# A change to a kernel

A Trainium2 kernel in Tile. Each change is traced through the code before it is run; then its result is given, and at the end why.

## The inputs

From the reference program:

~~~python
D_MODEL = 1024
BATCH = 1
SEQ = 1024
DEPTH = 2
MLA_HEADS = 8
QK_NOPE_DIM = 128
QK_ROPE_DIM = 64
V_HEAD_DIM = 128
Q_LORA_RANK = 384
KV_LORA_RANK = 256
ROPE_THETA = 10000.0
Q_BLOCK = 128
FOURIER_GROUPS = 4
FOURIER_GROUP_DIM = 128
FOURIER_WIDTH = FOURIER_GROUPS * FOURIER_GROUP_DIM
EVEN_IN_WIDTH = Q_LORA_RANK + KV_LORA_RANK + QK_ROPE_DIM + FOURIER_WIDTH
EVEN_MIX_WIDTH = MLA_HEADS * V_HEAD_DIM + FOURIER_WIDTH
SGU_CHUNK = 128
SGU_GROUPS = 8
SGU_WIDTH = 2 * D_MODEL
SGU_GROUP_DIM = SGU_WIDTH // SGU_GROUPS
D_FF = ((8 * D_MODEL + 3 * 256 - 1) // (3 * 256)) * 256
N_EVEN = (DEPTH + 1) // 2
N_ODD = DEPTH // 2
DN_ALPHA = (2 * DEPTH) ** 0.25
DN_BETA = (8 * DEPTH) ** -0.25
LN_EPS = 1e-5
RMS_EPS = 1e-6
kernel_name = "hybrid_mla_fnet_sgu_deepnorm_encoder"
_drawn_inputs = setup_inputs
def setup_inputs(seed: int = 0) -> dict:
    key = jax.random.key(seed)
    ks = jax.random.split(key, 24)
    def nrm(k, shape, scale):
        return jax.random.normal(k, shape, jnp.float32) * scale
    def gain(k, shape):
        return 1.0 + 0.02 * jax.random.normal(k, shape, jnp.float32)
    def small(k, shape):
        return 0.02 * jax.random.normal(k, shape, jnp.float32)
    E, O, L = N_EVEN, N_ODD, DEPTH
    return {
        "x": jax.random.normal(ks[0], (BATCH, SEQ, D_MODEL), jnp.float32),
        "even_w_in": nrm(ks[1], (E, D_MODEL, EVEN_IN_WIDTH), D_MODEL ** -0.5),
        "even_q_norm": gain(ks[2], (E, Q_LORA_RANK)),
        "even_w_uq": nrm(ks[3], (E, Q_LORA_RANK, MLA_HEADS * (QK_NOPE_DIM + QK_ROPE_DIM)), Q_LORA_RANK ** -0.5),
        "even_kv_norm": gain(ks[4], (E, KV_LORA_RANK)),
        "even_w_uk": nrm(ks[5], (E, KV_LORA_RANK, MLA_HEADS * QK_NOPE_DIM), KV_LORA_RANK ** -0.5),
        "even_w_uv": nrm(ks[6], (E, KV_LORA_RANK, MLA_HEADS * V_HEAD_DIM), KV_LORA_RANK ** -0.5 * DN_BETA),
        "even_w_out": nrm(ks[7], (E, EVEN_MIX_WIDTH, D_MODEL), EVEN_MIX_WIDTH ** -0.5 * DN_BETA),
        "odd_w_in": nrm(ks[8], (O, D_MODEL, 2 * SGU_WIDTH), D_MODEL ** -0.5),
        "odd_sgu_norm_g": gain(ks[9], (O, SGU_WIDTH)),
        "odd_sgu_norm_b": small(ks[10], (O, SGU_WIDTH)),
        "odd_w_spatial": nrm(ks[11], (O, SGU_GROUPS, SGU_CHUNK, SGU_CHUNK), SGU_CHUNK ** -0.5),
        "odd_b_spatial": gain(ks[12], (O, SGU_GROUPS, SGU_CHUNK)),
        "odd_w_out": nrm(ks[13], (O, SGU_WIDTH, D_MODEL), SGU_WIDTH ** -0.5 * DN_BETA),
        "mix_ln_g": gain(ks[14], (L, D_MODEL)),
        "mix_ln_b": small(ks[15], (L, D_MODEL)),
        "ffn_w_gate": nrm(ks[16], (L, D_MODEL, D_FF), D_MODEL ** -0.5),
        "ffn_w_up": nrm(ks[17], (L, D_MODEL, D_FF), D_MODEL ** -0.5 * DN_BETA),
        "ffn_w_down": nrm(ks[18], (L, D_FF, D_MODEL), D_FF ** -0.5 * DN_BETA),
        "ffn_ln_g": gain(ks[19], (L, D_MODEL)),
        "ffn_ln_b": small(ks[20], (L, D_MODEL)),
    }
def setup_inputs(seed=0):
    import zlib
    import numpy as np
    out = dict(_drawn_inputs(seed))
    spreads = {}
    factors = {'even_q_norm': 8.0,
     'even_w_uq': 5.425,
     'even_kv_norm': 8.0,
     'even_w_uk': 5.743,
     'even_w_uv': 4.923,
     'odd_sgu_norm_g': 8.0,
     'odd_sgu_norm_b': 8.0,
     'odd_b_spatial': 8.0}
    for name, (base, spread) in spreads.items():
        noise = np.random.default_rng([zlib.crc32(name.encode()), seed]).standard_normal(out[name].shape)
        drawn = base * np.exp(spread * noise) if base else spread * noise
        out[name] = __import__('jax').numpy.asarray(drawn.astype(out[name].dtype))
    for name, factor in factors.items():
        out[name] = (out[name] * factor).astype(out[name].dtype)
    return out
~~~

## The kernel

This version passes the check below. Parts that the changes do not touch are left out, as marked.

~~~python
import math
from contextlib import ExitStack
import numpy as np
import concourse.bass as bass
import concourse.tile as tile
from concourse import mybir
from concourse.masks import make_identity
F32 = mybir.dt.float32
F32R = mybir.dt.float32r
AF = mybir.ActivationFunctionType
ALU = mybir.AluOpType
AX = mybir.AxisListType
P = 128
D = 1024
S = 1024
NT = S // P
HEADS = 8
QL = 384
KVL = 256
NOPE = 128
ROPE = 64
FG = 4
FD = 128
DFF = 2816
SGU = 2048
# ... lines 26 to 31 stand in the diff
    ang = np.arange(S, dtype=np.float32)[:, None] * inv.astype(np.float32)[None, :]
    c, s = np.cos(ang).T, np.sin(ang).T
    rope_c = np.concatenate([c, c, c, c], 0).astype(np.float32)
    rope_s = np.concatenate([-s, s, -s, s], 0).astype(np.float32)
    n = np.arange(FD, dtype=np.int64)
    a = 2.0 * np.pi * ((n[:, None] * n[None, :]) % FD) / FD
    norm = 1.0 / math.sqrt(float(S) * FD)
    chan = np.concatenate([np.cos(a) * norm, np.sin(a) * norm], 1).astype(np.float32)
# ... lines 40 to 45 stand in the diff
        "t_rope_c": np.ascontiguousarray(rope_c),
        "t_rope_s": np.ascontiguousarray(rope_s),
        "t_chan": np.ascontiguousarray(chan),
# ... lines 49 to 54 stand in the diff
        self.tc, self.nc, self.a, self.out = tc, tc.nc, aps, out
        self.dump, self.upto = dump or {}, upto
        self.uid = 0
    def name(self, s):
        self.uid += 1
        return f"{s}{self.uid}"
    def pool(self, name, side, bufs=1):
        return self.tc.tile_pool(name=self.name(name), bufs=bufs, side=side, reuse_waits="tile")
    def sub(self, out, a, b):
        self.nc.vector.tensor_tensor(out, a, b, op=ALU.subtract)
    def split(self, hi, lo, src):
        self.nc.scalar.copy(hi, src)
        self.sub(lo, src, hi.bitcast(F32))
    def mm3(self, ps, l, r, start, stop):
        (lh, ll), (rh, rl) = l, r
        mm = self.nc.tensor.matmul
        mm(ps, lh, rh, start=start, stop=False)
        mm(ps, lh, rl, start=False, stop=False)
        mm(ps, ll, rh, start=False, stop=stop)
    def mm_bank(self, shape=(P, 512)):
# ... lines 75 to 91 stand in the diff
        self.wx, self.wcount = None, 0
    def more_weights(self, es, side):
        self.wx, self.wcount = es.enter_context(self.pool("wtx", side)), 0
    def wpair(self):
        pool, bufs = self.wp, self.wbufs[1]
        if self.wx is not None:
            self.wcount += 1
# ... lines 99 to 112 stand in the diff
        for k in range(8):
            nc.tensor.transpose(ps[:, k, :], src[:, k * P:(k + 1) * P], self.ident)
        hi, lo = xT[t // 4]
        c = slice((t % 4) * P, (t % 4 + 1) * P)
        self.split(hi[:, :, c], lo[:, :, c], ps)
    def xT_tiles(self, pool):
        return [tuple(pool.tile([P, 8, 512], F32R, tag=f"x{h}{b}", name=self.name("xT")) for h in "hl") for b in range(2)]
    def projT(self, ps, u, xT, tb, off=0, kn=8, width=P):
        hi, lo = u
        xh, xl = xT[tb]
        for k in range(kn):
            c = slice(off, off + width)
            self.mm3(ps, (hi[:, k, c], lo[:, k, c]), (xh[:, k, :], xl[:, k, :]), k == 0, k == kn - 1)
    def dstep(self, pages, units, first, post=None, after=None):
        nc = self.nc
        n = len(pages)
        for t in range(NT):
            for c in range(2):
                ps = self.mm_bank()
                tc_, cc = slice(t * P, (t + 1) * P), slice(c * 512, (c + 1) * 512)
                for i, ((ph, pl), (wh, wl)) in enumerate(zip(pages, units)):
                    self.mm3(ps, (ph[:, tc_], pl[:, tc_]), (wh[:, cc], wl[:, cc]), i == 0, i == n - 1)
                if first:
                    nc.vector.scalar_tensor_tensor(self.acc[t][:, cc], self.acc[t][:, cc], ALPHA, ps, ALU.mult, ALU.add)
                else:
# ... lines 138 to 149 stand in the diff
        self.nc.sync.dma_start(bt, b.partition_broadcast(P))
        return gt, bt
    def rstd_of(self, out, var, eps, mul=None):
        nc = self.nc
        n = out.shape[1]
        if mul is None:
            nc.vector.tensor_scalar(out, var, eps, None, op0=ALU.add)
# ... lines 157 to 163 stand in the diff
        rs = self.small.tile([P, 1], F32, tag="rs", name=self.name("rs"))
        for c in range(2):
# ... lines 166 to 173 stand in the diff
            self.ps = top.enter_context(tc.tile_pool(name="psum", bufs=2, space=bass.MemoryType.PSUM))
            dr = top.enter_context(tc.tile_pool(name="dram", bufs=1, space=bass.MemoryType.DRAM))
            cp = top.enter_context(self.pool("const", "left"))
            self.small = top.enter_context(self.pool("small", "left", bufs=4))
            self.ident = cp.tile([P, P], F32, name="ident")
            make_identity(nc, self.ident)
# ... lines 180 to 183 left out
            mix = [dr.tile([P, S], F32, name=f"mix{i}") for i in range(12)]
            xs = [dr.tile([P, D], F32, name=f"xs{i}") for i in range(NT)]
            self.even_front(mix)
            if self.upto <= 1:
                return
# ... lines 189 to 199 stand in the diff
                self.open_weights(top, 3, 4)
                vt = self.pool("vt", "left")
                vp = vt.__enter__()
                tpages = self.odd_front(xT2, vp)
            with ExitStack() as e2:
                self.more_weights(e2, "right")
                self.mlp_pools(e2, "right")
                for t in range(NT):
                    nc.sync.dma_start(self.acc[t], xs[t])
# ... lines 209 to 215 stand in the diff
    def dump_tiles(self, name, tiles):
        if name in self.dump:
            for i, t in enumerate(tiles):
                self.nc.sync.dma_start(self.dump[name][i * P:(i + 1) * P, :], t)
    def mlp_pools(self, es, side):
        self.hp = es.enter_context(self.pool("h", side, bufs=4))
        ap = es.enter_context(self.pool("acc", side))
        self.acc = [ap.tile([P, D], F32, name=self.name("acc")) for _ in range(NT)]
        self.gbp = es.enter_context(self.pool("gb", side))
        self.tp = es.enter_context(self.pool("mt", side, bufs=2))
    def hpair(self):
# ... lines 227 to 236 stand in the diff
            pair = lambda n: (cn.tile([P, S], F32R, name=n + "h"), cn.tile([P, S], F32R, name=n + "l"))
            cq = [pair(f"cq{i}") for i in range(3)]
            ckv = [pair(f"ckv{i}") for i in range(2)]
            kr = pair("kr")
            gq = cn.tile([P, 3], F32, name="gq")
            gkv = cn.tile([P, 2], F32, name="gkv")
            with ExitStack() as fs:
                fp = fs.enter_context(self.pool("fefo", "left"))
                fe = [fp.tile([P, 512], F32, name=f"fe{i}") for i in range(FG)]
                fo = [fp.tile([P, 512], F32, name=f"fo{i}") for i in range(FG)]
                f512 = fp.tile([P, FG], F32, name="f512")
                chan = fp.tile([P, 2, P], F32, name="chan")
# ... lines 249 to 292 stand in the diff
                        self.projT(ps1, u, xT, 1)
                        nc.scalar.copy(up, ps1)
                        rev = up[:, 511:0:-1]
                        nc.vector.tensor_tensor(fe[g][:, 1:512], ps0[:, 1:512], rev, op=ALU.add)
                        nc.vector.tensor_tensor(fo[g][:, 1:512], ps0[:, 1:512], rev, op=ALU.subtract)
# ... lines 298 to 300 left out
                    kv = self.rms(kvr, gkv, ckv, rp)
                    next(kv)
                    fold(0)
                    next(kv)
                    fold(1)
# ... lines 306 to 312 stand in the diff
                            self.projT(ps, u, xT, tb)
                            nc.scalar.copy(qr[i][:, tb * 512:(tb + 1) * 512], ps)
                    qn = self.rms(qr, gq, cq, rp)
# ... lines 316 to 320 left out
                self.fourier(fe, fo, f512, chan, mix)
            self.attention(cq, ckv, kr, rc, rs, mix)
    def rotate(self, pool, ps, c, s):
        nc = self.nc
        t = pool.tile([P, 512], F32, tag="rt", name=self.name("rt"))
        w = pool.tile([P, 512], F32, tag="rw", name=self.name("rw"))
        nc.scalar.copy(t, ps)
        for b in range(4):
            nc.sync.dma_start(w[b * 32:(b + 1) * 32, :], t[(b ^ 1) * 32:((b ^ 1) + 1) * 32, :])
        nc.gpsimd.tensor_tensor(t, t, c, op=ALU.mult)
        nc.gpsimd.tensor_tensor(w, w, s, op=ALU.mult)
        nc.vector.tensor_tensor(t, t, w, op=ALU.add)
        return t
    def rms(self, craw, gain, dst, rp):
        nc, n = self.nc, len(craw)
        sqs = []
        for tb in range(2):
# ... lines 338 to 349 left out
        pss = []
        for tb in range(2):
# ... lines 352 to 362 left out
    def fourier(self, fe, fo, f512, chan, mix):
        nc, a = self.nc, self.a
        with ExitStack() as es:
# ... lines 366 to 380 left out
            for k, src in ((0, fe), (1, fo)):
                for gr in range(FG):
                    ps = self.mm_bank((P, 4, P))
                    for st in range(4):
                        nc.tensor.matmul(ps[:, st, :], src[gr][:, st * P:(st + 1) * P], chan[:, k, :], start=True, stop=True)
                    c = slice(gr * P, (gr + 1) * P)
                    self.split(g[k][0][:, :, c], g[k][1][:, :, c], ps)
            ps = self.mm_bank()
            for gr in range(FG):
                nc.tensor.matmul(ps[0:1, gr * P:(gr + 1) * P], f512[:, gr:gr + 1], chan[:, 0, :], start=True, stop=True)
            self.split(gst[0], gst[1], ps[0:1, :])
            py = self.mm_bank((P, FG, 2))
            y512 = gp.tile([P, FG], F32, name="y512")
            asb = [gp.tile([P, 512], F32, name=self.name("asb")) for _ in range(FG)]
            for k in range(2):
# ... lines 396 to 409 stand in the diff
                        nc.tensor.matmul(acc[gr], gst[0][:, c], alt, start=False, stop=False)
                        nc.tensor.matmul(acc[gr], gst[1][:, c], alt, start=False, stop=True)
                        nc.scalar.copy(asb[gr], acc[gr])
                    for gr in range(FG):
                        c = slice(gr * P, (gr + 1) * P)
                        for st in range(4):
                            nc.tensor.matmul(py[:, gr, :], g[0][0][:, st, c], altc, start=st == 0, stop=False)
                            nc.tensor.matmul(py[:, gr, :], g[0][1][:, st, c], altc, start=False, stop=False)
                        nc.tensor.matmul(py[:, gr, :], gst[0][:, c], one, start=False, stop=False)
                        nc.tensor.matmul(py[:, gr, :], gst[1][:, c], one, start=False, stop=True)
                    nc.vector.tensor_copy(y512, py[:, :, 0])
                else:
                    for gr in range(FG):
                        y = gp.tile([P, S], F32, tag="yT", name=self.name("yT"), bufs=2)
                        self.sub(y[:, 0:512], asb[gr], acc[gr])
                        nc.vector.tensor_tensor(y[:, 1023:512:-1], asb[gr][:, 1:512], acc[gr][:, 1:512], op=ALU.add)
                        nc.vector.tensor_copy(y[:, 512:513], y512[:, gr:gr + 1])
# ... lines 427 to 455 stand in the diff
                    self.mm3(ps, (u[0][:, k, c], u[1][:, k, c]), (src[k][0][:, s], src[k][1][:, s]), k == 0, k == n - 1)
            def rope(hp, tb):
                d = st[hp]
                if tb == 0:
                    d["qs"] = [T([P, S], F32R, "qs", 3) for h in range(2)]
                s = slice(tb * 512, (tb + 1) * 512)
                ps = self.mm_bank()
                up(ps, d["ur"], 3, slice(0, P), cq, tb)
                rr = self.rotate(ap, ps, rc[:, s], rs[:, s])
                lo = T([P, 512], F32R, "rl")
                for h in range(2):
                    p = slice(h * 64, (h + 1) * 64)
                    qs = d["qs"][h]
                    self.split(qs[p, s], lo[p, :], rr[p, :])
                    o = slice((1 - h) * 64, (2 - h) * 64)
                    nc.sync.dma_start(qs.bitcast(F32)[o, s], lo.bitcast(F32)[p, :])
            def qk(hp, h, which, tb):
                d = st[hp]
                if tb == 0:
                    d[which, h] = tuple(T([P, S], F32R, f"{which}{x}{h}") for x in "hl")
                s = slice(tb * 512, (tb + 1) * 512)
                c = slice(h * P, (h + 1) * P)
                ps = self.mm_bank()
                if which == "q":
                    up(ps, d["un"], 3, c, cq, tb)
# ... lines 481 to 497 left out
            def scores(hp, h, qt):
# ... lines 499 to 503 left out
                for kb in range(2):
                    for i, (l, r) in enumerate(passes):
                        nc.tensor.matmul(sc[:, kb, :], l[:, s], r[:, kb * 512:(kb + 1) * 512], start=i == 0, stop=i == 4)
                nm = self.small.tile([P, 1], F32, tag="nm", name=self.name("nm"))
                den = self.small.tile([P, 1], F32, tag="den", name=self.name("den"))
                nc.vector.tensor_reduce(nm, sc, axis=AX.XY, op=ALU.max, negate=True)
                p = T([P, S], F32, "p", 2)
                nc.scalar.activation(p, sc.rearrange("p a b -> p (a b)"), AF.Exp, bias=nm, accum_out=den)
                nc.vector.reciprocal(den, den)
                nc.vector.tensor_scalar(p, p, den, None, op0=ALU.mult)
                d["p", h, qt] = p
            def turn(hp, h, qt):
                d = st[hp]
                if qt % 2 == 0:
                    d["pt"] = [tuple(T([P, 4, 256], F32R, f"pt{x}", 3) for x in "hl") for half in range(2)]
                p, pt = d.pop(("p", h, qt)), d["pt"]
                for half in range(2):
                    ps = self.mm_bank((P, 4, P))
                    for k in range(4):
                        kt = half * 4 + k
                        nc.tensor.transpose(ps[:, k, :], p[:, kt * P:(kt + 1) * P], self.ident)
                    o = slice((qt % 2) * P, (qt % 2 + 1) * P)
                    self.split(pt[half][0][:, :, o], pt[half][1][:, :, o], ps)
                if qt % 2 == 1:
# ... lines 528 to 544 stand in the diff
                return [lambda tb=tb, w=w: qk(hp, 1, w, tb) for w in "qk" for tb in range(2)]
            items = [(hp, h, qt) for hp in range(HEADS // 2) for h in range(2) for qt in range(NT)]
            weights(0)
# ... lines 548 to 550 left out
            for i in range(len(items) + 3):
                if i < len(items):
                    hp, h, qt = items[i]
                    if qt == 0 and h == 0:
                        side += back(hp)
                    if qt == 0 and h == 1 and hp + 1 < HEADS // 2:
                        weights(hp + 1)
                        side += front(hp + 1)
                    scores(hp, h, qt)
                    left = max(1, NT - 1 - qt)
                    for _ in range(-(-len(side) // left)):
                        side.pop(0)()
                if 1 <= i <= len(items):
                    turn(*items[i - 1])
                if i >= 3 and (i - 3) % 2 == 1:
                    hp, h, qt = items[i - 3]
                    pv(hp, h, qt // 2)
        self.dump_dram("mix", mix)
    def dump_dram(self, name, tiles):
        if name in self.dump:
            for i, t in enumerate(tiles):
# ... lines 572 to 584 stand in the diff
        groups = [order[i:i + 2] for i in range(0, 8, 2)] + [order[8:]]
# ... lines 586 to 595 stand in the diff
        self.dump_tiles("x0", self.acc)
# ... lines 597 to 607 stand in the diff
                for j, (ug, uu) in zip(js, us):
                    ps = self.s_bank()
                    self.projT(ps[:, 0, :], ug, xT, tb)
                    self.projT(ps[:, 1, :], uu, xT, tb)
                    c = slice(tb * 512, (tb + 1) * 512)
                    sg = self.tp.tile([P, 512], F32, tag="sg", name=self.name("sg"))
                    nc.scalar.activation(sg, ps[:, 0, :], AF.Silu)
# ... lines 615 to 621 stand in the diff
        gate_up((0, 1))
        done = 2
        for gi, js in enumerate(groups):
            last = gi == len(groups) - 1
            want = min(nj, js[-1] + 2)
            while done < want:
                gate_up((done,))
                done += 1
# ... lines 630 to 652 stand in the diff
                    ps = self.mm_bank((P, 256))
                    xh, xl = xT[t // 4]
                    s = slice((t % 4) * P, (t % 4 + 1) * P)
                    for k in range(8):
                        wh, wl = units[k // 4]
                        self.mm3(ps, (xh[:, k, s], xl[:, k, s]), (wh[:, k % 4, :], wl[:, k % 4, :]), k == 0, k == 7)
                    nc.scalar.activation(vpage[:, t, :], ps, AF.Gelu)
                    nc.vector.bn_stats(st[:, t, g, :], vpage[:, t, :])
            mv = T([P, NT, 2], F32, "mv")
            rstd = T([P, NT], F32, "rstd")
            for t in range(NT):
                nc.vector.bn_aggr(mv[:, t, :], st[:, t].rearrange("p g s -> p (g s)"))
            self.rstd_of(rstd, mv[:, :, 1], LN_EPS)
            tpages = []
            for g in range(8):
# ... lines 668 to 675 stand in the diff
                tpage = V().rearrange("p (j s) -> p j s", j=2)
# ... lines 677 to 683 stand in the diff
                        ut = T([P, 512], F32, "ut", 2)
                        nc.scalar.activation(ut, ps, AF.Gelu)
                        ss = self.mm_bank((P, 4, P))
                        for n in range(4):
                            nc.tensor.matmul(ss[:, n, :], vs[g][:, tb * 4 + n, jj * P:(jj + 1) * P], wsT[:, g, :], start=True, stop=True)
                        sb = T([P, 4, P], F32, "sb", 2)
                        nc.vector.tensor_tensor(sb, ss, bs[:, g, :].unsqueeze(1).broadcast_to([P, 4, P]), op=ALU.add)
                        nc.gpsimd.tensor_tensor(tpage[:, jj, tb * 512:(tb + 1) * 512], sb.rearrange("p n c -> p (n c)"), ut, op=ALU.mult)
# ... lines 692 to 704 stand in the diff
            last = gi == len(groups) - 1
            if last:
                vt.__exit__(None, None, None)
# ... lines 708 to 728 stand in the diff
        trunk(tc, aps, out)
    r = run_bass_kernel_spmd(nc, [arrays], core_ids=[0])
    return r.results[0]["out"]
~~~

## The check

Each version is built for the chip and then run in the instruction-level simulator with its race detector on. The run must end, and the outputs must be finite and agree with the reference within bounds. A version can fail by a data race, a semaphore race, a deadlock, NaN or inf, wrong values, a read of memory that it has not written, or a refusal by the build. The simulator fills memory that was never written with NaN and refuses most reads of bytes that still belong to an earlier tile. Tile gives a tile its slot at its first write; tiles of one tag take their slots in the order in which the code first writes them, while other ready work may be reordered; a deadlock over slots is found when the kernel is built. The race detector takes semaphore waits and drains, with what follows from them, as order. Queue order serves between TensorE's matmuls and transposes, except in the row-tile case below; on another engine it does not order a compute instruction's write after an earlier compute instruction's read, whatever the distance. It also counts as data races, when nothing orders them, two engines on one PSUM bank and 32-partition quadrant, reads included; two matmuls from different row tiles of one tiling mode into one bank and quadrant; and two Pool instructions in which different Q7 cores both read or both write the same 16 partitions, the cores being counted from each operand's start partition. A wait on an engine's compute instruction covers its earlier compute instructions. Most reads of SBUF or PSUM bytes last written under another tensor's name are refused, padding included.

## Change 1, to the kernel above

~~~diff
--- before.py
+++ after.py
@@ -26,6 +26,8 @@
 ALPHA = 4.0 ** 0.25
 LN_EPS = 1e-5
 RMS_EPS = 1e-6
+QUICK = 6
+LAG = 3
 SCALE = (NOPE + ROPE) ** -0.5
 def tables():
     inv = np.float32(1.0) / (np.float32(10000.0) ** (np.arange(0, ROPE, 2, dtype=np.float32) / np.float32(ROPE)))
@@ -40,6 +42,7 @@
     m = np.arange(S // 2, dtype=np.int64)
     b = 2.0 * np.pi * ((m[:, None] * m[None, :]) % S) / S
     seq = np.concatenate([np.cos(b), np.sin(b)], 0).astype(np.float32)
+    seq = seq.reshape(4, 2, P, 512).transpose(0, 2, 1, 3)
     alt = np.where(np.arange(512) % 2 == 0, 1.0, -1.0).astype(np.float32)
     altc = np.repeat(alt[:P, None], 2, axis=1)
     return {
@@ -49,6 +52,46 @@
         "t_seq": np.ascontiguousarray(seq),
         "t_alt": np.ascontiguousarray(alt[None, :]),
         "t_altc": np.ascontiguousarray(altc),
+    }
+def layouts(i):
+    c = np.ascontiguousarray
+    f = {n: np.asarray(v) for n, v in i.items()}
+    x = f["x"][0]
+    def cols(w, width=P, kn=8):
+        k, n = w.shape
+        w = w.reshape(k // (kn * P), kn, P, n // width, width).transpose(3, 0, 2, 1, 4)
+        return c(w.reshape(-1, P, kn * width))
+    w_in = f["even_w_in"][0]
+    kr = w_in[:, QL + KVL:QL + KVL + ROPE]
+    w_in = np.concatenate([w_in[:, QL:QL + KVL], kr, kr, w_in[:, :QL], w_in[:, QL + KVL + ROPE:]], 1)
+    uq = f["even_w_uq"][0].reshape(3, P, HEADS // 2, 2, NOPE + ROPE)
+    rope = uq[..., NOPE:].transpose(2, 1, 0, 3, 4).reshape(HEADS // 2, P, 384)
+    nope = uq[..., :NOPE].transpose(2, 1, 0, 3, 4).reshape(HEADS // 2, P, 768)
+    uk = f["even_w_uk"][0].reshape(2, P, HEADS // 2, 256)
+    uv = f["even_w_uv"][0].reshape(2, P, HEADS // 2, 256)
+    o_in = f["odd_w_in"][0]
+    return {
+        "x": c(x),
+        "xT": c(x.reshape(2, 512, 4, 2, P).transpose(0, 2, 4, 3, 1).reshape(2, 4, P, 1024)),
+        "w_in": cols(w_in),
+        "g_q": c(f["even_q_norm"][0].reshape(3, P).T),
+        "g_kv": c(f["even_kv_norm"][0].reshape(2, P).T),
+        "w_uqr": c(rope),
+        "w_uqn": c(nope),
+        "w_ukv": c(np.concatenate([uk, uv], 3).transpose(2, 1, 0, 3).reshape(HEADS // 2, P, 1024)),
+        "w_out": c(f["even_w_out"][0].reshape(12, P, D)),
+        "o_u": cols(o_in[:, :SGU]),
+        "o_v": cols(o_in[:, SGU:], 256, 4),
+        "o_g": c(f["odd_sgu_norm_g"][0]),
+        "o_b": c(f["odd_sgu_norm_b"][0]),
+        "o_ws": c(f["odd_w_spatial"][0].transpose(2, 0, 1).reshape(P, 8 * P)),
+        "o_bs": c(f["odd_b_spatial"][0].reshape(8 * P)),
+        "o_out": c(f["odd_w_out"][0].reshape(16, P, D)),
+        "ln_g": c(np.stack([f["mix_ln_g"], f["ffn_ln_g"]], 1)),
+        "ln_b": c(np.stack([f["mix_ln_b"], f["ffn_ln_b"]], 1)),
+        "w_gate": np.stack([cols(w) for w in f["ffn_w_gate"]]),
+        "w_up": np.stack([cols(w) for w in f["ffn_w_up"]]),
+        "w_down": c(f["ffn_w_down"].reshape(2, 22, P, D)),
     }
 class Trunk:
     def __init__(self, tc, aps, out, dump=None, upto=99):
@@ -75,17 +118,20 @@
         return self.ps.tile(list(shape), F32, tag="mm", name=self.name("mm"), bufs=4)
     def s_bank(self, shape=(P, 2, 512)):
         return self.ps.tile(list(shape), F32, tag="S", name=self.name("S"), bufs=2)
-    def raw(self, loads, n):
+    def raw(self, src):
         nraw, _, width = self.wbufs
         r = self.wp.tile([P, width], F32, tag="raw", name=self.name("raw"), bufs=nraw)
-        for view, src in loads:
-            self.nc.sync.dma_start(view(r), src)
+        r = r[:, :src.shape[1]]
+        self.nc.sync.dma_start(r, src)
         return r
-    def unit(self, loads, n):
-        r = self.raw(loads, n)
-        hi, lo = self.wpair()
-        self.split(hi[:, :n], lo[:, :n], r[:, :n])
-        return hi, lo
+    def unit(self, src, kn=None):
+        r = self.raw(src)
+        n = src.shape[1]
+        hi, lo = (t[:, :n] for t in self.wpair())
+        self.split(hi, lo, r)
+        if kn is None:
+            return hi, lo
+        return tuple(t.rearrange("p (k c) -> p k c", k=kn) for t in (hi, lo))
     def open_weights(self, es, raw, split, width=1024):
         self.wp = es.enter_context(self.pool("wts", "left"))
         self.wbufs = raw, split, width
@@ -99,14 +145,6 @@
             if self.wcount % (bufs + 1) == 0:
                 pool, bufs = self.wx, 1
         return tuple(pool.tile([P, 1024], F32R, tag=t, name=self.name(t), bufs=bufs) for t in ("whi", "wlo"))
-    def col_unit(self, w, c0, width=P, k0=0, kn=8):
-        n = kn * width
-        src = w[k0 * P:(k0 + kn) * P, c0:c0 + width].rearrange("(k p) c -> p k c", p=P)
-        hi, lo = self.unit([(lambda r: r[:, :n].rearrange("p (k c) -> p k c", k=kn), src)], n)
-        f = lambda t: t[:, :n].rearrange("p (k c) -> p k c", k=kn)
-        return f(hi), f(lo)
-    def row_unit(self, w, j):
-        return self.unit([(lambda r: r[:, :1024], w[j * P:(j + 1) * P, :])], 1024)
     def to_xT(self, src, t, xT):
         nc = self.nc
         ps = self.s_bank((P, 8, P))
@@ -138,12 +176,13 @@
                     nc.vector.tensor_tensor(self.acc[t][:, cc], self.acc[t][:, cc], ps, op=ALU.add)
             if post is not None:
                 post(t)
-                if t >= 2 and after is not None:
-                    after(t - 2)
+                if t >= LAG and after is not None:
+                    after(t - LAG)
         if after is not None:
-            after(NT - 2)
-            after(NT - 1)
-    def load_gb(self, pool, g, b):
+            for t in range(NT - LAG, NT):
+                after(t)
+    def load_gb(self, pool, layer, i):
+        g, b = self.a["ln_g"][layer, i], self.a["ln_b"][layer, i]
         gt = pool.tile([P, D], F32, tag="g", name=self.name("g"))
         bt = pool.tile([P, D], F32, tag="b", name=self.name("b"))
         self.nc.sync.dma_start(gt, g.partition_broadcast(P))
@@ -157,7 +196,7 @@
         else:
             nc.vector.tensor_scalar(out, var, mul, eps, op0=ALU.mult, op1=ALU.add)
         nc.gpsimd.tensor_tensor(out, out, self.mhalf[:, :n], op=ALU.pow)
-    def ln_tile(self, x, gb):
+    def ln_tile(self, x, gb, t):
         nc = self.nc
         st = self.small.tile([P, 2, 6], F32, tag="st", name=self.name("st"))
         mv = self.small.tile([P, 2], F32, tag="mv", name=self.name("mv"))
@@ -166,8 +205,15 @@
             nc.vector.bn_stats(st[:, c, :], x[:, c * 512:(c + 1) * 512])
         nc.vector.bn_aggr(mv, st)
         self.rstd_of(rs, mv[:, 1:2], LN_EPS)
-        nc.vector.scalar_tensor_tensor(x, x, mv[:, 0:1], gb[0], ALU.subtract, ALU.mult)
-        nc.vector.scalar_tensor_tensor(x, x, rs, gb[1], ALU.mult, ALU.add)
+        if t >= QUICK:
+            nc.vector.scalar_tensor_tensor(x, x, mv[:, 0:1], gb[0], ALU.subtract, ALU.mult)
+            nc.vector.scalar_tensor_tensor(x, x, rs, gb[1], ALU.mult, ALU.add)
+            return
+        nm = self.small.tile([P, 1], F32, tag="lm", name=self.name("lm"))
+        nc.vector.tensor_scalar(nm, mv[:, 0:1], rs, -1.0, op0=ALU.mult, op1=ALU.mult)
+        nc.scalar.activation(x, x, AF.Identity, bias=nm, scale=rs)
+        nc.vector.tensor_tensor(x, x, gb[0], op=ALU.mult)
+        nc.gpsimd.tensor_tensor(x, x, gb[1], op=ALU.add)
     def run(self):
         tc, nc, a = self.tc, self.nc, self.a
         with ExitStack() as top:
@@ -189,11 +235,11 @@
             with ExitStack() as e1:
                 xp = e1.enter_context(self.pool("xT1", "right"))
                 with ExitStack() as e2:
-                    self.open_weights(e2, 3, 5)
+                    self.open_weights(e2, 3, 6)
                     self.mlp_pools(e2, "left")
                     xT = self.out_proj(mix, xp)
                     def post(t):
-                        self.ln_tile(self.acc[t], self.gb)
+                        self.ln_tile(self.acc[t], self.gb, t)
                         nc.sync.dma_start(xs[t], self.acc[t])
                     xT2 = self.xT_tiles(xp)
                     self.ffn(0, xT, post, lambda t: self.to_xT(self.acc[t], t, xT2))
@@ -209,7 +255,7 @@
                 self.odd_out(tpages, vt)
                 xT = self.xT3
                 def post(t):
-                    self.ln_tile(self.acc[t], self.gb)
+                    self.ln_tile(self.acc[t], self.gb, t)
                     nc.sync.dma_start(self.out[0, t * P:(t + 1) * P, :], self.acc[t])
                 self.ffn(1, xT, post)
                 self.xp3.__exit__(None, None, None)
@@ -227,10 +273,9 @@
         return tuple(self.hp.tile([P, S], F32R, tag=t, name=self.name(t)) for t in ("hhi", "hlo"))
     def even_front(self, mix):
         nc, a = self.nc, self.a
-        w_in = a["even_w_in"][0]
-        C_KV, C_KR, C_F = QL, QL + KVL, QL + KVL + ROPE
+        col = lambda i: self.unit(a["w_in"][i], 8)
         with ExitStack() as keep:
-            self.open_weights(keep, 3, 3, 1152)
+            self.open_weights(keep, 4, 3)
             cn = keep.enter_context(self.pool("cn", "left"))
             rc = cn.tile([P, S], F32, name="rope_c")
             rs = cn.tile([P, S], F32, name="rope_s")
@@ -249,44 +294,43 @@
                 with ExitStack() as es:
                     xp = es.enter_context(self.pool("xT0", "right"))
                     xT = self.xT_tiles(xp)
-                    v3 = lambda r: r[:, :1024].rearrange("p (k c) -> p k c", k=8)
-                    def kr_unit():
-                        src = w_in[:, C_KR:C_KR + ROPE].rearrange("(k p) c -> p k c", p=P)
-                        hi, lo = self.unit([(lambda r: v3(r)[:, :, 0:ROPE], src), (lambda r: v3(r)[:, :, ROPE:P], src)], 1024)
-                        return v3(hi), v3(lo)
-                    with self.pool("xs", "right", bufs=4) as sp:
-                        for t in range(NT):
-                            xt = sp.tile([P, D], F32, tag="xt", name=self.name("xt"))
-                            if t < 2:
-                                for c in range(2):
-                                    nc.sync.dma_start(xt[:, c * 512:(c + 1) * 512], a["x"][0, t * P:(t + 1) * P, c * 512:(c + 1) * 512])
-                            else:
-                                nc.sync.dma_start(xt, a["x"][0, t * P:(t + 1) * P, :])
-                            self.to_xT(xt, t, xT)
-                            if t == 3:
-                                first = [self.col_unit(w_in, C_KV), self.col_unit(w_in, C_KV + P), kr_unit()]
-                    nc.scalar.dma_start(gq, a["even_q_norm"][0].rearrange("(k p) -> p k", p=P), allow_slow_non_contiguous=True)
-                    nc.scalar.dma_start(gkv, a["even_kv_norm"][0].rearrange("(k p) -> p k", p=P), allow_slow_non_contiguous=True)
-                    nc.scalar.dma_start(rc, a["t_rope_c"])
-                    nc.scalar.dma_start(rs, a["t_rope_s"])
-                    nc.scalar.dma_start(chan, a["t_chan"].rearrange("p (b c) -> p b c", b=2))
-                    nc.vector.tensor_scalar(gq, gq, SCALE, None, op0=ALU.mult)
                     rp = es.enter_context(self.pool("craw", "right"))
                     craw = lambda: rp.tile([P, S], F32, tag="craw", name=self.name("craw"), bufs=3)
+                    def load_x(tb, kc):
+                        r = self.raw(a["xT"][tb, kc]).rearrange("p (k c) -> p k c", k=2)
+                        hi, lo = xT[tb]
+                        k = slice(kc * 2, kc * 2 + 2)
+                        self.split(hi[:, k, :], lo[:, k, :], r)
+                    first = [col(0)]
+                    load_x(0, 0)
+                    load_x(0, 1)
+                    first.append(col(1))
+                    load_x(0, 2)
+                    load_x(0, 3)
+                    first.append(col(2))
+                    nc.scalar.dma_start(gq, a["g_q"])
+                    nc.scalar.dma_start(gkv, a["g_kv"])
+                    nc.vector.tensor_scalar(gq, gq, SCALE, None, op0=ALU.mult)
                     kvr = [craw(), craw()]
-                    kps = []
                     for tb in range(2):
                         c = slice(tb * 512, (tb + 1) * 512)
-                        for i, u in enumerate(first):
-                            ps = self.mm_bank()
-                            self.projT(ps, u, xT, tb)
-                            if i < 2:
-                                nc.scalar.copy(kvr[i][:, c], ps)
-                            else:
-                                rr = self.rotate(rp, ps, rc[:, c], rs[:, c])
-                                self.split(kr[0][:, c], kr[1][:, c], rr)
+                        pss = [self.mm_bank() for _ in first]
+                        for k in range(8):
+                            if tb == 1 and k % 2 == 0:
+                                load_x(1, k // 2)
+                            xh, xl = xT[tb]
+                            for ps, (hi, lo) in zip(pss, first):
+                                self.mm3(ps, (hi[:, k, :], lo[:, k, :]), (xh[:, k, :], xl[:, k, :]), k == 0, k == 7)
+                        if tb == 0:
+                            nc.scalar.dma_start(rc, a["t_rope_c"])
+                            nc.scalar.dma_start(rs, a["t_rope_s"])
+                            nc.scalar.dma_start(chan, a["t_chan"].rearrange("p (b c) -> p b c", b=2))
+                        for i in range(2):
+                            nc.scalar.copy(kvr[i][:, c], pss[i])
+                        rr = self.rotate(rp, pss[2], rc[:, c], rs[:, c])
+                        self.split(kr[0][:, c], kr[1][:, c], rr)
                     def fold(g):
-                        u = self.col_unit(w_in, C_F + g * FD)
+                        u = col(6 + g)
                         up = rp.tile([P, 512], F32, tag="fr", name=self.name("fr"), bufs=2)
                         ps0, ps1 = self.mm_bank(), self.mm_bank()
                         self.projT(ps0, u, xT, 0)
@@ -306,7 +350,7 @@
                     next(kv)
                     qr = []
                     for i in range(3):
-                        u = self.col_unit(w_in, i * P)
+                        u = col(3 + i)
                         qr.append(craw())
                         for tb in range(2):
                             ps = self.mm_bank()
@@ -396,14 +440,12 @@
                 banks = [self.s_bank() for _ in range(2)]
                 acc = [banks[gr // 2][:, gr % 2, :] for gr in range(FG)]
                 for h in range(2):
-                    r0 = k * 512 + h * 256
-                    v = lambda r: r[:, :1024].rearrange("p (k c) -> p k c", k=2)
-                    hi, lo = self.unit([(v, a["t_seq"][r0:r0 + 256, :].rearrange("(k p) c -> p k c", p=P))], 1024)
+                    u = self.unit(a["t_seq"][k * 2 + h].rearrange("p k c -> p (k c)"), 2)
                     for s2 in range(2):
                         st = h * 2 + s2
                         for gr in range(FG):
                             c = slice(gr * P, (gr + 1) * P)
-                            self.mm3(acc[gr], (g[k][0][:, st, c], g[k][1][:, st, c]), (v(hi)[:, s2, :], v(lo)[:, s2, :]), st == 0, k == 1 and st == 3)
+                            self.mm3(acc[gr], (g[k][0][:, st, c], g[k][1][:, st, c]), (u[0][:, s2, :], u[1][:, s2, :]), st == 0, k == 1 and st == 3)
                 if k == 0:
                     for gr in range(FG):
                         c = slice(gr * P, (gr + 1) * P)
@@ -427,29 +469,12 @@
                         nc.sync.dma_start(mix[8 + gr], y)
     def attention(self, cq, ckv, kr, rc, rs, mix):
         nc, a = self.nc, self.a
-        w_uq, w_uk, w_uv = a["even_w_uq"][0], a["even_w_uk"][0], a["even_w_uv"][0]
         with ExitStack() as es:
             ap = es.enter_context(self.pool("attn", "right"))
             T = lambda shape, dt, tag, bufs=1: ap.tile(shape, dt, tag=tag, name=self.name(tag), bufs=bufs)
             st = {}
             def weights(hp):
-                r = self.raw([(lambda r: r.rearrange("p (k c) -> p k c", k=3), w_uq[:, hp * 384:(hp + 1) * 384].rearrange("(k p) c -> p k c", p=P))], 1152)
-                rv = r.rearrange("p (k h c) -> p k h c", k=3, h=2)
-                un, ur = self.wpair(), self.wpair()
-                un = [t[:, :768].rearrange("p (k c) -> p k c", k=3) for t in un]
-                ur = [t[:, :384].rearrange("p (k c) -> p k c", k=3) for t in ur]
-                for h in range(2):
-                    c = slice(h * ROPE, (h + 1) * ROPE)
-                    self.split(ur[0][:, :, c], ur[1][:, :, c], rv[:, :, h, P:P + ROPE])
-                for h in range(2):
-                    c = slice(h * P, (h + 1) * P)
-                    self.split(un[0][:, :, c], un[1][:, :, c], rv[:, :, h, 0:P])
-                v = lambda r: r[:, :1024].rearrange("p (k c) -> p k c", k=2)
-                ukv = self.unit([
-                    (lambda r: v(r)[:, :, 0:256], w_uk[:, hp * 256:(hp + 1) * 256].rearrange("(k p) c -> p k c", p=P)),
-                    (lambda r: v(r)[:, :, 256:512], w_uv[:, hp * 256:(hp + 1) * 256].rearrange("(k p) c -> p k c", p=P)),
-                ], 1024)
-                st[hp] = {"un": un, "ur": ur, "ukv": [v(t) for t in ukv]}
+                st[hp] = {"ur": self.unit(a["w_uqr"][hp], 3), "un": self.unit(a["w_uqn"][hp], 3), "ukv": self.unit(a["w_ukv"][hp], 2)}
             def up(ps, u, n, c, src, tb):
                 s = slice(tb * 512, (tb + 1) * 512)
                 for k in range(n):
@@ -528,17 +553,17 @@
                     d["ptr", h, qt // 2] = pt
             def pv(hp, h, qb):
                 d = st[hp]
-                if qb == 0:
-                    d["page", h] = T([P, S], F32, "page")
+                if qb % 2 == 0:
+                    d["page", h] = T([P, 512], F32, "page")
                 page, pt = d["page", h], d.pop(("ptr", h, qb))
                 ps = self.mm_bank((P, 256))
                 vh, vl = d["v"][h]
                 for kt in range(NT):
                     ph, pl = (t[:, kt % 4, :] for t in pt[kt // 4])
                     self.mm3(ps, (vh[:, kt, :], vl[:, kt, :]), (ph, pl), kt == 0, kt == NT - 1)
-                nc.scalar.copy(page[:, qb * 256:(qb + 1) * 256], ps)
-                if qb == 3:
-                    nc.sync.dma_start(mix[hp * 2 + h], page)
+                nc.scalar.copy(page[:, (qb % 2) * 256:(qb % 2 + 1) * 256], ps)
+                if qb % 2 == 1:
+                    nc.sync.dma_start(mix[hp * 2 + h][:, (qb // 2) * 512:(qb // 2 + 1) * 512], page)
             def front(hp):
                 return [lambda: rope(hp, 0), lambda: rope(hp, 1)] + [lambda tb=tb, w=w: qk(hp, 0, w, tb) for w in "qk" for tb in range(2)] + [lambda t=t: val(hp, t) for t in range(4)]
             def back(hp):
@@ -572,13 +597,12 @@
                 self.nc.sync.dma_start(self.dump[name][i * P:(i + 1) * P, :], t)
     def out_proj(self, mix, xp):
         nc, a = self.nc, self.a
-        w = a["even_w_out"][0]
         for t in range(NT):
-            nc.sync.dma_start(self.acc[t], a["x"][0, t * P:(t + 1) * P, :])
-        gb = self.load_gb(self.gbp, a["mix_ln_g"][0], a["mix_ln_b"][0])
+            nc.sync.dma_start(self.acc[t], a["x"][t * P:(t + 1) * P, :])
+        gb = self.load_gb(self.gbp, 0, 0)
         xT = self.xT_tiles(xp)
         def post(t):
-            self.ln_tile(self.acc[t], gb)
+            self.ln_tile(self.acc[t], gb, t)
         def after(t):
             self.to_xT(self.acc[t], t, xT)
         order = [8, 9, 10, 11, 0, 1, 2, 3, 4, 5, 6, 7]
@@ -586,10 +610,10 @@
         for gi, ks in enumerate(groups):
             pages, units = [], []
             for k in ks:
-                units.append(self.row_unit(w, k))
-                r = self.raw([(lambda r: r[:, :1024], mix[k])], 1024)
+                units.append(self.unit(a["w_out"][k]))
+                r = self.raw(mix[k])
                 h = self.hpair()
-                self.split(h[0], h[1], r[:, :1024])
+                self.split(h[0], h[1], r)
                 pages.append(h)
             last = gi == len(groups) - 1
             self.dstep(pages, units, gi == 0, post if last else None, after if last else None)
@@ -597,11 +621,11 @@
         return xT
     def ffn(self, layer, xT, post, after=None):
         nc, a = self.nc, self.a
-        wg, wu, wd = a["ffn_w_gate"][layer], a["ffn_w_up"][layer], a["ffn_w_down"][layer]
-        self.gb = self.load_gb(self.gbp, a["ffn_ln_g"][layer], a["ffn_ln_b"][layer])
+        wg, wu, wd = a["w_gate"][layer], a["w_up"][layer], a["w_down"][layer]
+        self.gb = self.load_gb(self.gbp, layer, 1)
         pages = {}
         def gate_up(js):
-            us = [(self.col_unit(wg, j * P), self.col_unit(wu, j * P)) for j in js]
+            us = [(self.unit(wg[j], 8), self.unit(wu[j], 8)) for j in js]
             for j in js:
                 pages[j] = self.hpair()
             for tb in range(2):
@@ -615,7 +639,7 @@
                     nc.vector.tensor_tensor(sg, sg, ps[:, 1, :], op=ALU.mult)
                     self.split(pages[j][0][:, c], pages[j][1][:, c], sg)
         def down(js, first, last):
-            units = [self.row_unit(wd, j) for j in js]
+            units = [self.unit(wd[j]) for j in js]
             self.dstep([pages[j] for j in js], units, first, post if last else None, after if last else None)
         nj = DFF // P
         groups = [(j, j + 1) for j in range(0, nj - 4, 2)] + [tuple(range(nj - 4, nj))]
@@ -630,23 +654,18 @@
             down(js, gi == 0, last)
     def odd_front(self, xT, vp):
         nc, a = self.nc, self.a
-        w = a["odd_w_in"][0]
         with ExitStack() as es:
             op = es.enter_context(self.pool("odd", "left"))
             T = lambda shape, dt, tag, bufs=1: op.tile(shape, dt, tag=tag, name=self.name(tag), bufs=bufs)
             V = lambda: vp.tile([P, 2048], F32, tag="vt", name=self.name("vt"), bufs=9)
             bs = T([P, 8, P], F32, "bs")
-            nc.scalar.dma_start(bs, a["odd_b_spatial"][0].partition_broadcast(P))
-            wr = self.raw([(lambda r: r[:, :1024].rearrange("p (g q) -> p g q", g=8), a["odd_w_spatial"][0].rearrange("g p q -> p g q"))], 1024)
+            nc.scalar.dma_start(bs, a["o_bs"].rearrange("(g p) -> g p", g=8).partition_broadcast(P))
             wsT = T([P, 8, P], F32, "wsT")
-            ps = self.s_bank((P, 8, P))
-            for g in range(8):
-                nc.tensor.transpose(ps[:, g, :], wr[:, g * P:(g + 1) * P], self.ident)
-            nc.scalar.copy(wsT, ps)
+            nc.scalar.dma_start(wsT.rearrange("p g q -> p (g q)"), a["o_ws"])
             st = T([P, NT, 8, 6], F32, "st")
             vs = []
             for g in range(8):
-                units = [self.col_unit(w, SGU + g * 256, width=256, k0=4 * i, kn=4) for i in range(2)]
+                units = [self.unit(a["o_v"][g * 2 + i], 4) for i in range(2)]
                 vpage = V().rearrange("p (n c) -> p n c", n=NT)
                 vs.append(vpage)
                 for t in range(NT):
@@ -668,8 +687,8 @@
                 gs = T([P, 256], F32, "gs", 2)
                 bb = T([P, 256], F32, "bb", 2)
                 c = slice(g * 256, (g + 1) * 256)
-                nc.sync.dma_start(gs, a["odd_sgu_norm_g"][0, c].partition_broadcast(P))
-                nc.sync.dma_start(bb, a["odd_sgu_norm_b"][0, c].partition_broadcast(P))
+                nc.sync.dma_start(gs, a["o_g"][c].partition_broadcast(P))
+                nc.sync.dma_start(bb, a["o_b"][c].partition_broadcast(P))
                 for t in range(NT):
                     nc.vector.scalar_tensor_tensor(vs[g][:, t, :], vs[g][:, t, :], mv[:, t, 0:1], gs, ALU.subtract, ALU.mult)
                     nc.vector.scalar_tensor_tensor(vs[g][:, t, :], vs[g][:, t, :], rstd[:, t:t + 1], bb, ALU.mult, ALU.add)
@@ -677,7 +696,7 @@
                 tpages.append(tpage)
                 for jj in range(2):
                     j = g * 2 + jj
-                    u = self.col_unit(w, j * P)
+                    u = self.unit(a["o_u"][j], 8)
                     for tb in range(2):
                         ps = self.mm_bank()
                         self.projT(ps, u, xT, tb)
@@ -692,13 +711,12 @@
         return tpages
     def odd_out(self, tpages, vt):
         nc, a = self.nc, self.a
-        w = a["odd_w_out"][0]
-        gb = self.load_gb(self.gbp, a["mix_ln_g"][1], a["mix_ln_b"][1])
+        gb = self.load_gb(self.gbp, 1, 0)
         groups = [(j, j + 1) for j in range(0, 12, 2)] + [(12, 13, 14, 15)]
         for gi, js in enumerate(groups):
             pages, units = [], []
             for j in js:
-                units.append(self.row_unit(w, j))
+                units.append(self.unit(a["o_out"][j]))
                 h = self.hpair()
                 self.split(h[0], h[1], tpages[j // 2][:, j % 2, :])
                 pages.append(h)
@@ -708,21 +726,17 @@
                 self.xp3 = self.pool("xT3", "left")
                 xT = self.xT3 = self.xT_tiles(self.xp3.__enter__())
                 def post(t):
-                    self.ln_tile(self.acc[t], gb)
+                    self.ln_tile(self.acc[t], gb, t)
                 def after(t):
                     self.to_xT(self.acc[t], t, xT)
             self.dstep(pages, units, gi == 0, post if last else None, after if last else None)
 def trunk(tc, aps, out, dump=None, upto=99):
     Trunk(tc, aps, out, dump, upto).run()
-_INS = ["x", "even_w_in", "even_q_norm", "even_w_uq", "even_kv_norm", "even_w_uk", "even_w_uv", "even_w_out",
-        "odd_w_in", "odd_sgu_norm_g", "odd_sgu_norm_b", "odd_w_spatial", "odd_b_spatial", "odd_w_out",
-        "mix_ln_g", "mix_ln_b", "ffn_w_gate", "ffn_w_up", "ffn_w_down", "ffn_ln_g", "ffn_ln_b"]
 def kernel(**inputs):
     import concourse.bacc as bacc
     from concourse.bass_utils import run_bass_kernel_spmd
     nc = bacc.Bacc("TRN2", target_bir_lowering=False, num_devices=1)
-    arrays = {n: np.ascontiguousarray(inputs[n]) for n in _INS}
-    arrays.update(tables())
+    arrays = {**layouts(inputs), **tables()}
     aps = {n: nc.dram_tensor(n, v.shape, mybir.dt.from_np(v.dtype), kind="ExternalInput").ap() for n, v in arrays.items()}
     out = nc.dram_tensor("out", (1, S, D), F32, kind="ExternalOutput").ap()
     with tile.TileContext(nc) as tc:
~~~

### Trace

1. The hunks in order.
 - Constants: `QUICK = 6`, `LAG = 3`.
 - Tables: `t_seq` becomes (4,128,2,512).
 - `layouts`: host repacking of every input.
 - `raw`/`unit`: take one `[P, n]` source; `col_unit` and `row_unit` go.
 - `dstep`: transposes lag by `LAG`.
 - `load_gb`: indexes `ln_g[layer, i]`.
 - `ln_tile`: ACT/DVE/Pool path for t < 6, new `small` tag `lm`.
 - `run`: `open_weights(e2, 3, 6)`.
 - `even_front`: raw 4, width 1024; x arrives already transposed; three banks are interleaved; the `xs` pool is gone.
 - `fourier`: `t_seq` through `unit`.
 - Attention: `weights` is three units; `page` is `[P,512]`.
 - `out_proj`, `ffn`, `odd_front`, `odd_out`: new sources; `wsT` loaded directly.
 - `kernel`: arrays come from `layouts`.

2. `t_seq`. Row r = 256i + 128·s2 + p goes to [i][p][s2]. The old start was `k * 512 + h * 256`, so i = 2k+h, as in `a["t_seq"][k * 2 + h]`. The last trip, k=1, h=1, reads i=3. Flattened width is 1024, split as k=2. It matches.

3. `w_in`. The concatenation gives 256+64+64+384+512 = 1280 columns, ten units. Units 0-1 are kv, 2 is kr twice, 3-5 q, 6-9 Fourier. The code reads `col(0..2)`, `col(3 + i)`, `col(6 + g)`; the last index is 9. In `cols`, the transpose gives (unit, kblock, p, k, c), so `"p (k c) -> p k c"` with k=8 recovers row k·128+p.

4. `xT`. x is read as [tb, s, kc, k2, p] and becomes [tb][kc][p][k2, s]. `load_x(tb, kc)` puts it into `hi[:, kc*2:kc*2+2, :]`, feature (2kc+k2)·128+p, which is what `projT` contracts. For tb=0 all four chunks precede the loop. For tb=1, chunks 0..3 are written at k = 0,2,4,6, each before the matmuls reading pages k and k+1. Every byte of `xT` has a writer before `fold` and q use it.

5. Attention weights. `rope` is (hp, p, k, h, 64): 384 columns, k=3, c=128, with h at h·64. `nope` is 768 columns, c=256, h at h·128, as `slice(h * P, (h + 1) * P)` expects. `w_ukv` is (hp,p,k,512) with K in 0:256 and V in 256:512, the old placement. `unit` slices raw and split tiles to n, so the unwritten tails at 384 and 768 are never read.

6. Odd layer. `o_v` reshapes to (2,4,P,8,256), then unit g·2+i, k=4, c=256; the read `units[k // 4]`, `wh[:, k % 4, :]` agrees. `o_ws` is w[g,p,q] as [q, g·128+p]; the removed transpose put `wr[p, q]` at [q, g, p], the same. Its DMA fills all of `wsT` before the matmul that reads it, and Tile makes that wait. `o_bs` is one vector viewed as (8,128), broadcast to `[P,8,128]`. The norm vectors are 1-D slices.

7. Other layouts. `w_gate` and `w_up` are (2,22,P,1024), indexed [layer][j], j up to 21. `w_down` row blocks, `w_out` 12 and `o_out` 16 match the old j·128 starts. `ln_g` stacks mix at 0 and ffn at 1; the calls use `(0,0)`, `(1,0)` and `(layer, 1)`. `g_q` is (P,3), `g_kv` (P,2). The scale on `gq` follows its DMA.

8. PSUM in the front. Could three open accumulation groups disturb one another? `mm_bank()` is 512 fp32, one 2 KiB bank per tile, and the Trainium skill says a first matmul clears bits only in its own bank. tb=0 uses slots 0,1,2; tb=1 uses 3,0,1. Slots 0 and 1 are freed by the tb=0 `kvr` copies, which need only tb=0 matmuls. No cycle, and no two engines share a live bank without a dependence.

9. Weight slots in the front. The three `first` units hold all three split pairs through tb=1; nothing in that span asks for a fourth, since `load_x` uses only `raw`. `fold(0)` then wants a pair, freed by the tb=1 matmuls, which precede it. Raw slots are freed by their own splits. `weights(hp + 1)` comes at h=1, qt=0: `back(hp)` was emptied by qt=6 of h=0 (`left` is 1 there), so `un`, `ur` and `ukv` readers are issued earlier. No deadlock.

10. `rc`, `rs`, `chan` are DMAed after the tb=0 matmuls in the code, before `rotate`. Dependencies are recorded in that order, so `rotate` reads written bytes.

11. `ln_tile`, t < 6. `nm = mean · rs · -1`; ACT computes x·rs + nm, then DVE multiplies by g and Pool adds b. Equal to the old (x − mean)·g·rs + b up to rounding. The operands are `[P,1]` fp32 pointers in SBUF; Identity takes bias and scale; Pool sees only SBUF. The DVE inputs start at partition 0, one quadrant. Each step is a cross-engine dependence on `x`, tracked by Tile. The `lm` slot is written by DVE and released by the ACT read, four deep. Could `gb` be overwritten by `ffn`'s `load_gb` while Pool reads it? The same tag with one slot waits for every accessor of the old tile, Pool included.

12. `LAG`. In-loop `after` covers t−3 = 0..4 and the tail covers 5,6,7: eight calls, each once, after its `post`. In layer 0, `xT2` shares slots with `xT`; `want` reaches 22 before the last `down`, so all `gate_up` readers are issued first.

13. `page`. For qb=0 the tile starts, qb=1 fills 256:512 and stores to columns 0:512; qb=2 starts a new tile in the one slot after that store; qb=3 stores 512:1024. Both halves of `mix` precede its `raw` read under the same name. It closes.

14. Space, layer 0, bytes per partition. Raw 3·4096 = 12288; split 6·2·4096 = 49152; h 32768; acc 32768; g,b 8192; sg 4096; total left 139264. Right `xT1`: 4·16384 = 65536. Sum 204800 against about 212992, leaving 8192. `ident` is 512 and `small` tags cost four small slots each, under 2 KiB; the `const` lines 180-183 are left out, but `[P,8]`-sized helpers would fit.

15. Space, attention. Left: raw 16384, splits 24576, `cn` 57344 = 98304. Right: rt/rw/rl 6144, qs 12288, q/k 32768, p 8192, pt 24576, page 2048 = 86016, plus V in left-out lines, about 24576. Sum about 208896; net growth is 2560 − 2048 = 512.

16. Space, front. Left 98304 + fe/fo 16384 + chan 1024 + small; right 65536 + craw 12288 + rt/rw 4096 + fr 4096. About 201.7 KB, up 2560 on before, leaving about 11 KB for `const`, `small` and the left-out `rms` tiles. The total cannot be formed; nothing printed shows an overflow.

17. Weighing. No printed line gives a wrong index, unwritten read, unordered access or slot cycle. The riskiest new access is the tb=1 read of `xT` pages inside the interleaved loop, closed by `if tb == 1 and k % 2 == 0: load_x(1, k // 2)`. What remains is the space of step 16, resting on unseen tiles. The forecast is a pass.

Verdict before the run: it passes the check (chance of passing: 88 in 100).

### Result

The version passed the check.

## Why change 1 passed

A near version read memory that it had not written, or went out of bounds:

~~~text
RuntimeError: Attempt to read data for sbuf tensor rope_c_101 (id: 9) accessed memory that's uninitialized
~~~

From that version to this one:

~~~diff
--- before.py
+++ after.py
@@ -322,5 +322,5 @@
                             for ps, (hi, lo) in zip(pss, first):
                                 self.mm3(ps, (hi[:, k, :], lo[:, k, :]), (xh[:, k, :], xl[:, k, :]), k == 0, k == 7)
-                        if tb == 1:
+                        if tb == 0:
                             nc.scalar.dma_start(rc, a["t_rope_c"])
                             nc.scalar.dma_start(rs, a["t_rope_s"])
~~~

The version holds because each byte of `rc` and `rs` is written, in code order, before its first reader. The new front issues the table loads inside the `tb` loop: `if tb == 0:` guards `nc.scalar.dma_start(rc, a["t_rope_c"])`, and in that same trip `rr = self.rotate(rp, pss[2], rc[:, c], rs[:, c])` follows. `rotate` multiplies by `c` with `nc.gpsimd.tensor_tensor(t, t, c, op=ALU.mult)`, so columns 0 to 511 of `rc` are needed in trip 0.

The near version had `if tb == 1:`. Trip 0 then read `rc[:, 0:512]` with the only load still one trip later. Tile orders accesses as the code records them, so a later write cannot serve an earlier read; it would wait behind it. The message, "sbuf tensor rope_c_101 ... accessed memory that's uninitialized", names the tile that `rc` declares as `name="rope_c"`; the reader is most likely that Pool multiply, which the message does not name. `rs` would be read unwritten next (not run).

The deciding rule, no read of unwritten memory, comes from the check's text and the message. On a chip the near version would multiply by stale SBUF bytes (not run).

The trace in hindsight. Step 10 decided the place where the near version broke: the loads stand in trip 0, ahead of `rotate`. Step 17 ranked the tb=1 read of `xT` as riskier, yet the near version failed at `rc`. Recounted sums agree: 204800 in step 14, 98304 and 86016 in step 15, 201728 bytes in step 16. Step 14 assumed small helpers in left-out lines, step 15 assumed V at "about 24576", and step 16 left the `rms` tiles open; the pass settles that all of these fit, and that the slot arguments of steps 8, 9 and 12 meet no deadlock.

To carry over. When a change moves a constant table's load into a loop, check that the guard fires in the first trip that reads the table and that the load stands before that read in the code.
